# A change to a kernel

A Trainium2 kernel in raw Bass. Each change is traced through the code before it is run; then its result is given, and at the end why.

## The inputs

From the reference program:

~~~python
D_MODEL = 1024
BATCH = 1
SEQ = 256
DEPTH = 1
SSM_EXPAND = 2
SSM_D_INNER = SSM_EXPAND * D_MODEL
SSM_HEAD_DIM = 64
SSM_HEADS = SSM_D_INNER // SSM_HEAD_DIM
SSM_GROUPS = 4
SSM_STATE = 128
SSM_CONV = 4
SSM_CHUNK = 128
SSM_CONV_DIM = SSM_D_INNER + 2 * SSM_GROUPS * SSM_STATE
ATT_HEADS = 16
ATT_HEAD_DIM = 64
ATT_WIDTH = ATT_HEADS * ATT_HEAD_DIM
IDX_HEADS = 8
IDX_HEAD_DIM = 64
TOPK_MAX = 256
Q_BLOCK = 128
NEG_INF = -1e30
MEM_LEN = 256
X_HEADS = 4
X_HEAD_DIM = D_MODEL // X_HEADS
MOE_GROUPS = 4
MOE_EXPERTS_PER_GROUP = 8
MOE_EXPERTS = MOE_GROUPS * MOE_EXPERTS_PER_GROUP
MOE_TOPK = 2
MOE_HIDDEN = 512
EPS = 1e-6
IN_SPLIT_SIZES = (SSM_D_INNER, SSM_CONV_DIM, SSM_HEADS,
                  ATT_WIDTH, ATT_HEAD_DIM, ATT_HEAD_DIM,
                  IDX_HEADS * IDX_HEAD_DIM, IDX_HEAD_DIM, IDX_HEADS,
                  D_MODEL, D_MODEL)
D_IN_PROJ = sum(IN_SPLIT_SIZES)
kernel_name = "hybrid_ssd_dsa_hmoe_block"
~~~

The reference program's inputs, by name, type and shape:

~~~text
x: float32 [1, 256, 1024]
mem: float32 [1, 256, 1024]
norm_mix: float32 [1, 1024]
w_in: float32 [1, 1024, 8936]
conv_w: float32 [1, 3072, 4]
conv_b: float32 [1, 3072]
dt_bias: float32 [1, 32]
a_log: float32 [1, 32]
d_skip: float32 [1, 32]
ssm_norm: float32 [1, 2048]
w_ssm_out: float32 [1, 2048, 1024]
w_att_out: float32 [1, 1024, 1024]
w_mix_out: float32 [1, 1024, 1024]
norm_x: float32 [1, 1024]
norm_mem: float32 [1, 1024]
w_xq: float32 [1, 1024, 1024]
w_xkv: float32 [1, 1024, 2048]
w_xo: float32 [1, 1024, 1024]
norm_moe: float32 [1, 1024]
w_rg: float32 [1, 1024, 4]
b_rg: float32 [1, 4]
w_re: float32 [1, 1024, 32]
b_re: float32 [1, 32]
w_e_gate: float32 [1, 32, 1024, 512]
w_e_up: float32 [1, 32, 1024, 512]
w_e_down: float32 [1, 32, 512, 1024]
norm_final: float32 [1024]
~~~

## The kernel

This version passes the check below. Parts that the changes do not touch are left out, as marked.

~~~python
import concourse.bass as bass
from concourse import mybir
from contextlib import ExitStack
F32 = mybir.dt.float32
F32R = mybir.dt.float32r
I32 = mybir.dt.int32
ACT = mybir.ActivationFunctionType
ALU = mybir.AluOpType
AXX = mybir.AxisListType.X
P = 128
SEQ, D = 256, 1024
NT = SEQ // P
KT = D // P
EPS = 1e-6
D_INNER, N_STATE, N_GROUPS, SSM_HEADS, HEAD = 2048, 128, 4, 32, 64
CONV_K = 4
ATT_HEADS, IDX_HEADS, TOPK = 16, 8, 64
X_HEADS = 4
# ... lines 19 to 25 left out
RING = 5
# ... lines 27 to 34 left out
def hybrid_block(nc, x, mem, norm_mix, w_in, conv_w, conv_b, dt_bias, a_log, d_skip, ssm_norm,
# ... lines 36 to 38 left out
    with ctx:
# ... lines 40 to 44 left out
        KB = 1024
        sizes = (("raw", 40), ("hi", 24), ("zs", 16), ("gates", 16), ("xdt", 16), ("ys", 16), ("bc", 8), ("q", 8),
                 ("x", 8), ("u", 8), ("work", 18), ("misc", 20))
        base = (nc.sbuf_base + 63) // 64 * 64
        at, total = {}, 0
        for region, kb in sizes:
            at[region] = base + total
            total += kb * KB
        ctx.enter_context(nc.sbuf_tensor("arena", [P, (total + 64) // 4], F32))
        def place(name, shape, region, dt=F32, skip=0):
            return nc.alloc_sbuf_tensor_at(name, shape, dt, offset=at[region] + skip)
        raw_w = place("raw_w", [P, RING, UNIT], "raw")
        lo_w = place("lo_w", [P, RING, UNIT], "raw", F32R)
# ... lines 58 to 60 left out
        gates = place("gates", [P, 16, SEQ], "gates")
        xdt = place("xdt", [P, NT, D_INNER], "xdt")
# ... lines 63 to 65 left out
        a_hi = place("a_hi", [P, 8, SEQ], "bc", F32R)
        qT = place("qT", [P, 8, SEQ], "q")
        a_lo = place("a_lo", [P, 8, SEQ], "q", F32R)
        xres = place("xres", [P, NT, D], "x")
        u_lo = place("u_lo", [P, KT, SEQ], "x", F32R)
        u_hi = place("u_hi", [P, KT, SEQ], "u", F32R)
        outb = place("outb", [P, NT, D], "misc")
        homes = (("zs", 0), ("xdt", 0), ("gates", 0), ("ys", 0), ("raw", 16), ("raw", 0), ("raw", 32), ("bc", 0), ("x", 0))
        moe_slot = [place(f"moe{s}", [P, 4096], region, skip=kb * KB) for s, (region, kb) in enumerate(homes)]
        moe_buf = place("moe_buf", [P, 4096], "hi", skip=8 * KB)
        moe_slot = [[t[:, 0:2048], t[:, 2048:4096]] for t in moe_slot + [moe_buf]]
        qiT = place("qiT", [P, 4, SEQ], "misc")
        k2 = place("k2", [P, SEQ], "misc", skip=4 * KB)
        ki2 = place("ki2", [P, SEQ], "misc", skip=5 * KB)
        acs_rows = place("acs_rows", [P, SEQ], "misc", F32R, skip=6 * KB)
        vwdT = place("vwdT", [P, SEQ], "misc", skip=7 * KB)
        dA_four = place("dA_four", [P, NT, 4, SSM_HEADS], "misc", skip=7 * KB)
        isc, selm, dist, caus = (place(n, [P, 384], "misc", skip=8 * KB + 1536 * i)
                                 for i, n in enumerate(("isc", "selm", "dist", "caus")))
        cbm = place("cbm", [P, N_GROUPS, 384], "misc", skip=14 * KB)
        xn_hi = place("xn_hi", [P, NT, KT, P], "misc", F32R)
        xn_lo = place("xn_lo", [P, NT, KT, P], "misc", F32R, skip=8 * KB)
# ... lines 88 to 94 stand in the diff
        iota64 = sb("iota64", [P, CAP])
        prm = sb("prm", [P, 448])
        wr = sb("wr", [P, KT, 36])
        st = sb("st", [P, 480])
        flat_xdt = xdt[:, :, :].rearrange("p a b -> p (a b)")
        flat_ys = ysT[:, :, :].rearrange("p a b -> p (a b)")
        flat_work = work[:, :, :].rearrange("p a b -> p (a b)")
        flat_qi = qiT[:, :, :].rearrange("p a b -> p (a b)")
        xn0 = flat_xdt[:, 0:2048].rearrange("p (i d) -> p i d", i=NT)
        memx = xn0
        memn = flat_xdt[:, 2048:4096].rearrange("p (i d) -> p i d", i=NT)
# ... lines 106 to 112 stand in the diff
        rel = flat_work[:, 1536:1536 + 1536].rearrange("p (n w) -> p n w", n=2)
        prob = work[:, 0:4, :]
        probT = work[:, 4:6, :]
        albi = flat_qi[:, 0:768].rearrange("p (h w) -> p h w", h=2)
        seg = work[:, 0:4, :]
        mdec = work[:, 4:8, :]
        ysq = flat_work[:, 3072:3072 + 1536].rearrange("p (n w) -> p n w", n=6)
        pX = flat_work[:, 0:2048].rearrange("p (n w) -> p n w", n=4)
# ... lines 121 to 144 left out
        xg = place("xg", [P, KT, 4 * CAP], "work", skip=8 * KB)
        y_pair_hi = place("y_pair_hi", [P, 2, 512], "hi", F32R, skip=8 * KB)
        y_pair_lo = place("y_pair_lo", [P, 2, 512], "hi", F32R, skip=12 * KB)
# ... lines 148 to 151 left out
        S = place("S", [P, NT, 4, CAP], "work", F32R)
        ST = [place(f"ST{o}", [P, NT, P], "work", F32R, skip=(2 + o) * KB) for o in range(2)]
        gain_f = flat_work[:, 1024:2048]
        junk = place("junk", [P, 4, 512], "misc", skip=8 * KB)
        rt = flat_work[:, 4096:4608]
        bank = [ctx.enter_context(nc.psum_tensor(f"bank{i}", [P, 512], F32)) for i in range(8)]
        acc_bank = [[bank[0], bank[1]], [bank[6], bank[7]]]
        landed = [sem(f"landed{s}") for s in range(RING)]
# ... lines 160 to 180 left out
        tr_evac = sem("tr_evac")
# ... lines 182 to 201 left out
        r_ready, seg_ready, dec_ready, m_ready, y_ready, y_used = (
            sem(n) for n in ("r_ready", "seg_ready", "dec_ready", "m_ready", "y_ready", "y_used"))
        yg_ready, sq_ready, ssq_mm, ssq_rows = (sem(n) for n in ("yg_ready", "sq_ready", "ssq_mm", "ssq_rows"))
        y_hi_done, y_lo_done = sem("y_hi_done"), sem("y_lo_done")
        pv_lo, mix_ready, mix_hi, mix_lo, xo_lo = (
            sem(n) for n in ("pv_lo", "mix_ready", "mix_hi", "mix_lo", "xo_lo"))
        gn_ms, gn_rstd = sem("gn_ms"), sem("gn_rstd")
        xs_ready, xmx_ready, xexp_done, xpn_ready, xpt_ready, xpt_evac, xo_ready, xo_evac = (
            sem(n) for n in ("xs_ready", "xmx_ready", "xexp_done", "xpn_ready", "xpt_ready", "xpt_evac",
# ... lines 211 to 243 left out
            return s, 16 * (past + each.index(6 * o + off) + 1) + 16 * len(each) * j
        convolved = [f"bc{b}" for b in range(8)] + [f"xs{b}" for b in range(16)]
        conv_and_q = [s for j in range(4) for s in convolved[6 * j:6 * j + 6] + [f"q{2 * j}", f"q{2 * j + 1}"]]
# ... lines 247 to 254 stand in the diff
        by_conv = [s[:2] in ("bc", "xs") for s in steps]
        by_act = [not d and not c for d, c in zip(by_dve, by_conv)]
        CONV_0 = STEP["bc0"]
# ... lines 258 to 264 stand in the diff
        def xt_bank(j, i):
            return bank[6 if (j, i) == (3, 1) else 7]
        def wait_evac(eng, name_or_n):
            n = STEP[name_or_n] if isinstance(name_or_n, str) else name_or_n
            if by_dve[n]:
                eng.wait_ge(evac_dve, sum(by_dve[:n + 1]))
            elif by_conv[n]:
                eng.wait_ge(conv_done, conv_no[steps[n]] + 1)
            else:
                eng.wait_ge(evac_act, sum(by_act[:n + 1]))
        def cols(w, c0, n):
            return w[0, :, c0:c0 + n].rearrange("(p t) n -> p t n", t=KT)
        def rows(w, half, c0):
            return w[0, 512 * half:512 * half + 512, c0:c0 + 512].rearrange("(t p) n -> p t n", p=P)
        conv_and_q_units = [(s.rstrip("0123456789"), {"b": C_B, "x": C_XS, "q": C_Q}[s[0]], int(s.lstrip("bcxsq")) // 2)
                            for s in conv_and_q[::2]]
# ... lines 281 to 288 stand in the diff
                elif kind == "so":
                    units.append((f"so{j}", w[0, :, P * j:P * j + P].rearrange("(t p) n -> p t n", p=P), 16))
                elif kind in ("vx", "mo", "xo"):
                    for half in range(2):
                        src = cols(w, c0 + 512 * j, 512)[:, 4 * half:4 * half + 4, :] if kind == "vx" \
                            else rows(w, half, 512 * j)
                        units.append((f"{kind}{j}{half}", src, 4))
                        LAST_STEP[f"{kind}{j}{half}"] = f"{kind}{j}{half}"
                else:
                    units.append((f"{kind}{j}", cols(w, c0 + 256 * j, 256), KT))
                if kind == "so":
                    LAST_STEP[f"so{j}"] = f"so{j}"
                elif kind not in ("vx", "mo", "xo"):
                    LAST_STEP[f"{kind}{j}"] = f"{kind}{2 * j + 1}"
        UN = {u[0]: n for n, u in enumerate(units)}
        PIECES = [[(0, C_K, HEAD), (HEAD, C_KI, HEAD)],
                  [(SM_V, C_V, HEAD), (SM_WI, C_WI, IDX_HEADS), (SM_DT, C_DT, TM_W - SM_DT)]]
        def unit_len(n):
            return KT * P if n in (UN["kk"], UN["tm"]) else UNIT
        def parts(name):
            n = UN[name]
            return [w[:, 0:unit_len(n)].rearrange("p (t n) -> p t n", t=units[n][2])
                    for w in (hi_w[:, n % HI_RING, :], lo_w[:, n % RING, :])]
        FIRST_STEP = {f"{k}{2 * j}": f"{k}{j}" for k in ("qi", "bc", "xs", "q", "z", "g", "ao", "kx", "qx")
                      for j in range(8) if f"{k}{j}" in UN}
        FIRST_STEP.update({"k": "kk", "tm": "tm"})
        FIRST_STEP.update({f"so{j}": f"so{j}" for j in range(8)})
        FIRST_STEP.update({f"{k}{j}{h}": f"{k}{j}{h}" for k in ("vx", "mo", "xo") for j in range(2) for h in range(2)})
        def landed_value(n):
            return 16 * (n // RING + 1) + (16 * (len(PIECES[n % RING]) - 1) if n % RING < len(PIECES) else 0)
        def wait_low(eng, n):
            eng.wait_ge(lo_done, n + 1)
        def wait_used(eng, n):
            eng.wait_ge(proj_ready, STEP[LAST_STEP[units[n][0]]] + 1)
        block = ctx.enter_context(nc.Block())
        @block.sync
        def _(sp):
            def load_part(s, a, e, w, h):
                t = HID * D // P // w.shape[3]
                src = w[0:1, bass.ds(e, 1), :, :].rearrange("o e (p t) n -> p (o e t) n", p=P)
                src = src[:, t // 2 * h:t // 2 * h + t // 2, :]
                sp.dma_start(moe_slot[s][a][:, :].rearrange("p (t n) -> p t n", t=t // 2), src)\
                    .then_inc(moe_landed[s][a], 16)
            def first_load(g, a):
                load_part(MOE_RING if g == TENTH else turn_of(g), a, 2 * (g // 6) + a, *load_of(g // 6, g % 6))
            small_dmas = [(prow[0:24, :], conv_b[0, :].rearrange("(b p) -> b p", p=P)),
# ... lines 335 to 340 left out
                          (g_mem, norm_mem[0, :].rearrange("(p t) -> p t", t=KT)),
                          (g_x, norm_x[0, :].rearrange("(p t) -> p t", t=KT)),
                          (g_moe, norm_moe[0, :].rearrange("(p t) -> p t", t=KT)),
# ... lines 344 to 348 left out
            for i in range(NT):
                sp.dma_start(xres[:, i, :], x[0, P * i:P * i + P, :]).then_inc(x_tile[i], 16)
            sp.dma_start(g_mix, norm_mix[0, :].rearrange("(p t) -> p t", t=KT)).then_inc(gmix_in, 16)
            for n, (name, src, k) in enumerate(units):
                if n == RING:
                    sp.wait_ge(evac_act, 1)
                    sp.dma_start(k2[HEAD:P, :], k2[0:HEAD, :]).then_inc(k_copied, 16)
                    sp.dma_start(ki2[0:HEAD, :], ki2[HEAD:P, :]).then_inc(k_copied, 16)
                if n >= RING:
                    wait_used(sp, n - RING)
                dst = raw_w[:, n % RING, 0:unit_len(n)].rearrange("p (t n) -> p t n", t=k)
                if n < len(PIECES):
                    for d0, s0, w in PIECES[n]:
                        sp.dma_start(dst[:, :, d0:d0 + w], cols(w_in, s0, w)).then_inc(landed[n], 16)
                else:
                    sp.dma_start(dst, src).then_inc(landed[n % RING], 16)
                if n == 2:
                    for dst, src in small_dmas:
                        sp.dma_start(dst, src).then_inc(prm_in, 16)
                if name == "ao3":
                    sp.wait_ge(y_ready, 16)
                    for i in range(NT):
                        sp.dma_start(memx[:, i, :], mem[0, P * i:P * i + P, :]).then_inc(mem_in, 16)
                if name == "so4":
# ... lines 373 to 388 stand in the diff
                    first_load(4, 1)
# ... lines 390 to 398 stand in the diff
            over_ring(6, 1, raw_slot=1)
            over_ring(7, 1, hi_slot=0)
            over_ring(3, 0, hi_slot=1)
            over_ring(5, 0, raw_slot=2)
            first_load(8, 0)
            first_load(8, 1)
            sp.wait_ge(residual_in, 1)
            sp.wait_ge(xn_lo_done, NT)
            first_load(9, 0)
            for g in range(MOE_RING + 1, MOE_GROUPS):
                turn = turn_of(g) - MOE_RING
                sp.wait_ge(group_used, turn + 1 if turn < TENTH else turn + 2)
                for a in range(2):
                    load_part(turn_of(g) % MOE_RING, a, 2 * (g // 6) + a, *load_of(g // 6, g % 6))
            sp.wait_ge(route_ready, 1)
            n_pass = sp.value_load(n_it[0:1, 1:2], min_val=1, max_val=MAX_PASSES)
            with sp.If(n_pass > 1):
                with sp.Fori(1, n_pass) as r:
                    with sp.Fori(0, PAIRS // 2) as j:
                        for m in range(12):
                            used = m - 9 if m >= 9 else m + 9 - 12 if m < 3 else m - 12
                            sp.wait_ge(group_used, MOE_GROUPS * r + 12 * j + used + 1)
                            for a in range(2):
                                load_part((turn_of(LOOPED) + m) % MOE_RING, a, 4 * j + 2 * (m // 6) + a, *load_of(1, m % 6))
            for i in range(NT):
                sp.wait_ge(f_out, i + 1)
                sp.dma_start(out[0, P * i:P * i + P, 512:1024], outb[:, i, 512:1024]).then_inc(stored, 16)
                sp.wait_ge(f_scaled, i + 1)
                sp.dma_start(out[0, P * i:P * i + P, 0:512], outb[:, i, 0:512]).then_inc(stored, 16)
            sp.wait_ge(stored, 16 * 2 * NT)
# ... lines 429 to 524 left out
        def _(act):
# ... lines 526 to 531 left out
            def split_hi_through(n):
                while split[0] <= min(n, len(units) - 1):
                    m = split[0]
                    act.wait_ge(landed[m % RING], landed_value(m))
# ... lines 536 to 542 left out
            def transposed_hi(dst, between=None):
                for i in range(NT):
                    for q in range(2):
                        g = group[0]
                        act.wait_ge(tr_gain, g + 1)
                        nc.scalar.activation(dst[:, 4 * q:4 * q + 4, P * i:P * i + P],
                                             tr_tmp[:, g % 2, :].rearrange("p (k t) -> p k t", k=4), ACT.Copy)\
                            .then_inc(tr_hi, 1)
                        group[0] += 1
                    if i == 0 and between is not None:
                        split_hi_through(between)
# ... lines 554 to 581 left out
            def evac(name, dst, scale=1.0, src=None):
                n = STEP[name]
                if name in FIRST_STEP:
                    split_hi_through(UN[FIRST_STEP[name]] + 2)
                act.wait_ge(proj_ready, n + 1)
                src = bank[bank_no[n]][:, 0:SEQ] if src is None else src
                nc.scalar.activation(dst, src, ACT.Copy, scale=scale).then_inc(evac_act, 1)
# ... lines 589 to 606 left out
            nc.scalar.activation(st[:, 160:224], st[:, 160:224], ACT.Exp).then_inc(dt_exp, 1)
# ... lines 608 to 622 left out
            def conv_last_tap(n, name):
# ... lines 624 to 629 left out
                nc.scalar.activation(cacc[:, n % 4, :], bank[bank_no[STEP[name]]][:, 0:SEQ], ACT.Identity,
                                     scale=cw[:, 3, ch:ch + 1], bias=cbias[:, ch:ch + 1]).then_inc(conv_tap, 1)
# ... lines 632 to 635 left out
            def xt_out(j, i):
                act.wait_ge(xt_ready, 2 * j + i + 1)
                nc.scalar.activation(xdt[:, i, 512 * j:512 * j + 512], xt_bank(j, i)[:, :], ACT.Copy).then_inc(xt_evac, 1)
# ... lines 639 to 669 left out
            def values_hi(b):
                act.wait_ge(pv_ready, b + 1)
                nc.scalar.activation(a_hi[:, b, :], bank[6 + b % 2][:, 0:SEQ], ACT.Copy).then_inc(pv_evac, 1)
# ... lines 673 to 692 left out
            def gated_hi(b):
                act.wait_ge(yg_ready, b + 1)
                nc.scalar.activation(y_hi[:, b, :], ysT[:, b, :], ACT.Copy, scale=sgain[:, b:b + 1])\
                    .then_inc(y_hi_done, 1)
            def decays(b):
                for h in (2 * b, 2 * b + 1):
                    act.wait_ge(seg_ready, h + 1)
                    sg = seg[:, h % 4, :]
                    nc.scalar.activation(sg, sg, ACT.Exp).then_inc(dec_ready, 1)
            decays(0)
            split_hi_through(UN["g0"] + 2)
            values_hi(7)
            decays(1)
            evac("g0", gates[:, 0, :])
            wait_evac(act, "z15")
            nc.scalar.activation(zs[:, :, :], zs[:, :, :], ACT.Silu).then_inc(zsilu, 1)
            evac("g1", gates[:, 1, :])
            decays(2)
            for b in range(2, 16):
                evac(f"g{b}", gates[:, b, :])
# ... lines 713 to 717 left out
            split_hi_through(UN["ao0"] + 2)
# ... lines 719 to 722 left out
            nc.scalar.activation(gates[:, 8:16, :], gates[:, 8:16, :], ACT.Sigmoid).then_inc(gsig, 1)
            gated_hi(14)
            gated_hi(15)
            nc.scalar.activation(gates[:, 0:8, :], gates[:, 0:8, :], ACT.Sigmoid).then_inc(gsig, 1)
            split_hi_through(UN["ao1"] + 2)
            act.wait_ge(mem_in, 32)
            norm_stats(1, memx, memn, between=UN["ao2"] + 2)
            act.wait_ge(gn_ms, 1)
            nc.scalar.activation(rs_bc, rs_bc, ACT.Sqrt).then_inc(gn_rstd, 1)
            split_hi_through(UN["ao3"] + 2)
            transposed_hi(u_hi)
            for b in range(8):
                split_hi_through(UN[f"so{b}"] + 2)
                if b >= 1:
                    act.wait_ge(mix_ready, b)
# ... lines 738 to 744 stand in the diff
            def mem_values(c):
# ... lines 746 to 773 stand in the diff
                act.wait_ge(rstd_done, 6 + i)
                nc.scalar.activation(xn_hi[:, i, :, :], xres[:, i, :].rearrange("p (c k) -> p k c", k=KT), ACT.Copy,
                                     scale=st[:, 14 + i:15 + i]).then_inc(xn_hi_done, 1)
            act.wait_ge(rexp_in, 1)
            nc.scalar.activation(rt[:, 80:88], rt[:, 80:88], ACT.Exp).then_inc(rexp_done, 1)
            act.wait_ge(rexp_in, 2)
            nc.scalar.activation(rt[:, 256:320], rt[:, 256:320], ACT.Exp).then_inc(rexp_done, 1)
            act.wait_ge(rl_ready, NT)
            act.dma_start(gain_f, norm_final.rearrange("(o d) -> o d", o=1).to_broadcast([P, D]))\
# ... lines 783 to 809 left out
            for i in range(NT):
                act.wait_ge(f_gained, i + 1)
                act.wait_ge(f_rstd, i + 1)
                nc.scalar.activation(outb[:, i, 0:512], outb[:, i, 0:512], ACT.Copy, scale=st[:, 136 + i:137 + i])\
                    .then_inc(f_scaled, 1)
        @block.vector
        def _(dve):
# ... lines 817 to 823 left out
            def split_lo_through(n):
                while split[0] <= min(n, len(units) - 1):
                    m = split[0]
                    split[0] += 1
                    w = unit_len(m)
                    dve.wait_ge(hi_done, m + 1)
                    tt(lo_w[:, m % RING, 0:w], raw_w[:, m % RING, 0:w], hi_w[:, m % HI_RING, 0:w].bitcast(F32),
                       ALU.subtract).then_inc(lo_done, 1)
# ... lines 832 to 843 left out
            def columns_of(i, gain, hiT, loT, tiles=1):
                def low(i, q, g):
                    dve.wait_ge(tr_hi, g + 1)
                    blk = (slice(None), slice(4 * q, 4 * q + 4), slice(P * i, P * i + P))
                    tt(loT[blk], tr_tmp[:, g % 2, :].rearrange("p (k t) -> p k t", k=4), hiT[blk].bitcast(F32),
                       ALU.subtract).then_inc(tr_evac, 1)
                before = None
                for ii in range(i, i + tiles):
                    for q in range(2):
                        g = group[0]
                        dve.wait_ge(tr_ready, g + 1)
                        if g >= 2:
                            dve.wait_ge(tr_evac, g - 1)
# ... lines 857 to 865 left out
            def rows_turned(c, i):
                g = group[0]
                dve.wait_ge(tr_ready, g + 1)
                nc.vector.tensor_copy(tT[:, 4 * c:4 * c + 4, P * i:P * i + P],
                                      bank[2 + g % 2][:, :].rearrange("p (k t) -> p k t", k=4)).then_inc(tr_evac, 1)
# ... lines 871 to 953 left out
            def softmax_in(b):
# ... lines 955 to 963 left out
                for a in range(2):
# ... lines 965 to 967 left out
                    last = nc.vector.tensor_reduce(out=st[:, c + 2 * a + 1:c + 2 * a + 2], in_=pb[:, 128:384],
                                                   axis=AXX, op=ALU.max, negate=True)
# ... lines 970 to 1024 left out
            def exponents(b):
# ... lines 1026 to 1030 left out
                for a in range(2):
# ... lines 1032 to 1036 left out
                    ts_(sg[:, 256:384], rr[:, 128:256], bias3[:, 2, h:h + 1], 0.0, ALU.add, ALU.min)\
                        .then_inc(seg_ready, 1)
# ... lines 1039 to 1055 left out
            def att_gate(b):
# ... lines 1057 to 1060 left out
                tt(gates[:, 8 + b, :], bank[n % 2][:, 0:SEQ], gates[:, 8 + b, :], ALU.mult).then_inc(evac_dve, 1)
            for b in range(8):
# ... lines 1063 to 1072 left out
                if b == 5:
                    columns_of(0, g_mem, u_hi, m_lo)
                if b == 7:
                    columns_of(1, g_mem, u_hi, m_lo)
            dve.wait_ge(gn_rstd, 1)
            dve.wait_ge(gsig, 2)
            for b in range(8):
                n = STEP[f"so{b}"]
                split_lo_through(UN[f"so{b}"] + 2)
                link(tt(gates[:, b, :], gates[:, b, :], rs_bc, ALU.mult))
# ... lines 1083 to 1088 left out
                tt(m, bank[n % 2][:, 0:SEQ], gates[:, b, :], ALU.mult).then_inc(evac_dve, 1)
                wait_evac(dve, n)
                tt(m, m, gates[:, 8 + b, :], ALU.add).then_inc(mix_ready, 1)
                dve.wait_ge(mix_hi, b + 1)
                tt(a_lo[:, b, :], m, a_hi[:, b, :].bitcast(F32), ALU.subtract).then_inc(mix_lo, 1)
            def residual_add(prefix, c, i):
# ... lines 1095 to 1098 left out
                split_lo_through(UN[f"{prefix}00"] + 3 + 2 * c + i)
# ... lines 1100 to 1104 left out
            def residual_and_norm(prefix, nn, dst):
                split_lo_through(UN[f"{prefix}00"] + 2)
                for c in range(2):
                    for i in range(NT):
                        residual_add(prefix, c, i)
                for i in range(NT):
                    wait_evac(dve, f"{prefix}1{i}")
# ... lines 1112 to 1136 stand in the diff
                    dve.wait_ge(xexp_done, n + 1)
                    link(nc.vector.reciprocal(st[:, 120 + n:121 + n], st[:, 112 + n:113 + n]))
                    pb = pX[:, 2 * (h % 2) + i, 0:256]
                    ts_(pb, pb, st[:, 120 + n:121 + n], None, ALU.mult).then_inc(xpn_ready, 1)
            def cross_turned(h):
                dve.wait_ge(xpt_ready, h + 1)
                if h >= 2:
                    dve.wait_ge(xo_ready, h - 1)
                half = slice(256 * (h % 2), 256 * (h % 2) + 256)
# ... lines 1146 to 1160 stand in the diff
            for i in range(NT):
                rows_turned(0, i)
            residual_add("xo", 1, 0)
            inverse_mean_of_rows(3, 0)
            residual_add("xo", 1, 1)
# ... lines 1166 to 1174 left out
            def rows_lo(i):
                dve.wait_ge(xn_hi_done, i + 1)
                stt(xn_lo[:, i, :, :], xres[:, i, :].rearrange("p (c k) -> p k c", k=KT), st[:, 14 + i:15 + i],
# ... lines 1178 to 1193 left out
            link(nc.vector.tensor_reduce(out=gmx, in_=glog, axis=AXX, op=ALU.max))
            link(tt(oh_g, glog, over(gmx, GROUPS), ALU.is_equal))
            link(tt(oh_g, oh_g, rev4.unsqueeze(1).to_broadcast([P, NT, GROUPS]), ALU.mult))
            link(nc.vector.tensor_reduce(out=tmp2, in_=oh_g, axis=AXX, op=ALU.max))
# ... lines 1198 to 1218 left out
            nc.vector.tensor_reduce(out=most, in_=bank[5][:, 64:96], axis=AXX, op=ALU.max).then_inc(counts_read, 1)
# ... lines 1220 to 1304 left out
        def _(pe):
            mm, tp = nc.tensor.matmul, nc.tensor.transpose
            group = [0]
            def use_unit(name):
                wait_low(pe, UN[name])
                return parts(name)
            def product(dst, left, right, first, last):
                mm(dst, left[0], right[0], start=first, stop=False)
                mm(dst, left[0], right[1], start=False, stop=False)
                return mm(dst, left[1], right[0], start=False, stop=last)
            u_parts, m_parts, a_parts, y_parts = (u_hi, u_lo), (u_hi, m_lo), (a_hi, a_lo), (y_hi, y_lo)
            def transposes_of(xn, i, split=True):
                pe.wait_ge(xn_ready, group[0] // 2 + 1)
                for q in range(2):
                    g = group[0]
                    if g >= 2:
                        pe.wait_ge(tr_gain if split else tr_evac, g - 1)
                    for k in range(4):
                        last = tp(bank[2 + g % 2][:, P * k:P * k + P], xn[:, i, 4 * q + k::KT], ident[:, :])
                    last.then_inc(tr_ready, 1)
                    group[0] += 1
            def transposes(xn):
                for i in range(NT):
                    transposes_of(xn, i)
# ... lines 1329 to 1334 left out
            def fm_step(name, w, c0, act_parts, nk=KT):
                b = bank_of(name)
                for k in range(nk):
                    last = product(b[:, 0:SEQ], [x[:, k, c0:c0 + P] for x in w], [x[:, k, :] for x in act_parts],
                                   k == 0, k == nk - 1)
                last.then_inc(proj_ready, 1)
            def tm_steps(prefix, c, act_parts, sem=None, halves=None, between=None):
# ... lines 1342 to 1351 stand in the diff
                        for k in range(4):
                            last = product(banks[i][:, :], [x[:, 4 * half + k, P * i:P * i + P] for x in act_parts],
                                           [x[:, k, :] for x in w], half == 0 and k == 0, half == 1 and k == 3)
                        if half == 1:
                            last.then_inc(proj_ready, 1)
# ... lines 1357 to 1363 left out
            for k in range(KT):
                mm(b[:, 0:SEQ], hi[:, k, :], u_hi[:, k, :], start=(k == 0), stop=False)
            pe.wait_ge(tr_evac, 4)
            for k in range(KT):
                mm(b[:, 0:SEQ], hi[:, k, :], u_lo[:, k, :], start=False, stop=False)
            wait_low(pe, UN["kk"])
            for k in range(KT):
                last = mm(b[:, 0:SEQ], lo[:, k, :], u_hi[:, k, :], start=False, stop=(k == KT - 1))
            last.then_inc(proj_ready, 1)
            fm_step("tm", use_unit("tm"), 0, u_parts)
            def parameters_turned():
# ... lines 1375 to 1378 left out
                mm(bank[5][:, 0:16], sel2[:, :], drow[:, :], start=True, stop=True).then_inc(prm_tr, 1)
            def two_heads(q, k, b):
                for lo, hi in ((0, P), (P, SEQ)):
                    for a in range(2):
                        h = slice(64 * a, 64 * a + 64)
                        last = mm(bank[4 + a][:, lo:lo + hi], q[h, b, lo:hi], k[h, 0:hi], start=True, stop=True)
# ... lines 1385 to 1393 left out
            for b in range(4):
                if b % 2 == 0:
                    w = use_unit(f"qi{b // 2}")
                fm_step(f"qi{b}", w, P * (b % 2), u_parts)
# ... lines 1398 to 1423 left out
            def x_turned(j, i):
                pe.wait_ge(conv_silu, 8 + 4 * (j + 1))
                if (j, i) == (3, 1):
                    pe.wait_ge(acs_done, 3)
                elif 2 * j + i:
                    pe.wait_ge(xt_evac, 2 * j + i)
                for c in range(4):
                    last = tp(xt_bank(j, i)[:, P * c:P * c + P], ysT[:, 4 * j + c, P * i:P * i + P], ident[:, :])
                last.then_inc(xt_ready, 1)
# ... lines 1433 to 1490 left out
            def cumsum_rows(b):
                if b < 2:
                    pe.wait_ge(sc_used, 16)
                else:
                    pe.wait_ge(seg_ready, 2 * (b - 1))
                for a in range(2):
                    left = head_sel[:, 2 * b + a:2 * b + a + 1].to_broadcast([P, P])
                    last = mm(bank[4 + b % 2][:, 256 * a:256 * a + 256], left, acs_rows[:, :], start=True, stop=True)
                last.then_inc(r_ready, 1)
            def sum_squares(j):
                pe.wait_ge(sq_ready, 4 * j + 4)
                for a in range(4):
                    last = mm(bank[2][32 * a:32 * a + 32, 0:SEQ], ones[:, 0:32], ysq[:, (4 * j + a) % 6, :],
# ... lines 1504 to 1507 left out
            for b in range(16):
                if b + 1 < 16:
                    cumsum_rows(b + 1)
                if b % 2 == 0:
                    w = use_unit(f"g{b // 2}")
                fm_step(f"g{b}", w, P * (b % 2), u_parts)
# ... lines 1514 to 1520 left out
                for a in range(2):
                    h = 2 * b + a
                    last = weighted_sum(bank[6 + b % 2][64 * a:64 * a + 64, :], xdt[:, 0, HEAD * h:HEAD * h + HEAD],
                                        xdt[:, 1, HEAD * h:HEAD * h + HEAD], mdec[:, 2 * ((b + 1) % 2) + a, :])
# ... lines 1525 to 1527 left out
            for b in range(8):
                if b % 2 == 0:
                    w = use_unit(f"ao{b // 2}")
                fm_step(f"ao{b}", w, P * (b % 2), a_parts)
                if b == 1:
                    sum_squares(3)
                if b == 2:
                    pe.wait_ge(ssq_rows, 1)
                    mm(bank[2][:, SEQ:2 * SEQ], ones[:, :], rs_bc, start=True, stop=True).then_inc(ssq_mm, 1)
                if b == 4:
                    pe.wait_ge(gn_ms, 1)
                    transposes_of(memn, 0)
                if b == 6:
                    transposes_of(memn, 1)
            pe.wait_ge(y_lo_done, 16)
# ... lines 1543 to 1574 stand in the diff
                    pe.wait_ge(xpt_evac, h - 1)
                for m in range(2):
                    for i in range(NT):
                        last = tp(bank[2 + h % 2][:, 256 * m + P * i:256 * m + P * i + P],
                                  pX[:, 2 * (h % 2) + i, P * m:P * m + P], ident[:, :])
                last.then_inc(xpt_ready, 1)
            def x_values(h):
                pe.wait_ge(xpt_evac, h + 1)
                if h < 2:
                    pe.wait_ge(y_used, 16)
                else:
                    pe.wait_ge(xo_lo, h - 1)
                for c in range(2):
                    f0 = 256 * h + P * c
                    for m in range(2):
# ... lines 1590 to 1604 stand in the diff
                pe.wait_ge(tr_evac, g - 1)
                for k in range(4):
                    last = tp(bank[2 + g % 2][:, P * k:P * k + P], xres[:, i, 512 * c + P * k:512 * c + P * k + P], ident[:, :])
                last.then_inc(tr_ready, 1)
                group[0] += 1
            def router_logits(c, i):
                pe.wait_ge(tr_evac, 13 + 2 * c + i)
                for k in range(4 * c, 4 * c + 4):
# ... lines 1613 to 1619 stand in the diff
                rows_turned(1, i)
            for c in range(2):
                for i in range(NT):
                    router_logits(c, i)
            def residual_sum(i, c):
                return mm(acc_bank[i][c][:, :], ident[:, :], xres[:, i, 512 * c:512 * c + 512], start=True,
# ... lines 1626 to 1630 left out
            mm(bank[5][:, 0:32], tri[:, :], m_t[:, 0, :], start=True, stop=True)
            mm(bank[5][:, 32:64], ones[:, :], m_t[:, 0, :], start=True, stop=False)
            mm(bank[5][:, 32:64], tri[:, :], m_t[:, 1, :], start=False, stop=True)
            mm(bank[5][:, 64:96], ones[:, :], m_t[:, 0, :], start=True, stop=False)
            mm(bank[5][:, 64:96], ones[:, :], m_t[:, 1, :], start=False, stop=True).then_inc(rpos, 1)
            residual_sum(1, 1).then_inc(residual_in, 1)
            def gather(turn, b0=2):
                pe.wait_ge(m_sel, turn + 1)
                for q in range(4):
                    if q >= 2:
                        pe.wait_ge(m_xg, 4 * turn + q - 1)
                    for k in (2 * q, 2 * q + 1):
                        for i in range(NT):
                            for part in (xn_hi, xn_lo):
                                last = mm(bank[b0 + q % 2][:, 256 * (k % 2):256 * (k % 2) + 256], part[:, i, k, :], S[:, i, :, :],
                                          start=(i == 0 and part is xn_hi), stop=(i == NT - 1 and part is xn_lo))
                    last.then_inc(m_gath, 1)
            def first_gather():
                pe.wait_ge(m_sel, 1)
                pe.wait_ge(xn_hi_done, NT)
                for part in (xn_hi, xn_lo):
                    if part is xn_lo:
                        pe.wait_ge(xn_lo_done, NT)
                    for q in range(4):
                        if part is xn_hi and q == 3:
                            pe.wait_ge(counts_read, 1)
                        for k in (2 * q, 2 * q + 1):
                            for i in range(NT):
                                last = mm(bank[FIRST_ROWS[q]][:, 256 * (k % 2):256 * (k % 2) + 256], part[:, i, k, :], S[:, i, :, :],
                                          start=(part is xn_hi and k % 2 == 0 and i == 0),
                                          stop=(part is xn_lo and k % 2 == 1 and i == NT - 1), skip_group_check=True)
                        if part is xn_lo:
                            last.then_inc(m_gath, 1)
            def first_layer(ps, where, off, o, rows_at=None):
                for h in range(2):
# ... lines 1666 to 1668 left out
                    for k in range(KT // 2 * h, KT // 2 * h + KT // 2):
# ... lines 1670 to 1768 left out
~~~

## The check

Each version is built for the chip and then run in the instruction-level simulator with its race detector on. The run must end, and the outputs must be finite and agree with the reference within bounds. A version can fail by a data race, a semaphore race, a deadlock, NaN or inf, wrong values, a read of memory that it has not written, or a refusal by the build. The simulator fills memory that was never written with NaN and refuses most reads of bytes that still belong to an earlier tile.

## Change 1, to the kernel above

~~~diff
--- before.py
+++ after.py
@@ -88,7 +88,7 @@
         comb_all = place("comb_all", [P, NT, MAX_PASSES * EXPERTS], "misc", skip=16 * KB)
         small_tm = sb("small_tm", [P, NT, TM_W])
         work = place("work", [P, 12, 384], "work")
-        m_lo = place("m_lo", [P, KT, SEQ], "work", F32R, skip=6 * KB)
+        m_lo = place("m_lo", [P, KT, SEQ], "xdt", F32R)
         ident = sb("ident", [P, P])
         tri = sb("tri", [P, P])
         ones = sb("ones", [P, P])
@@ -106,7 +106,7 @@
         kxT = place("kxT", [P, KT, SEQ], "misc")
         vx = place("vx", [P, NT, D], "misc", skip=8 * KB)
         xn1 = flat_ys[:, 2048:4096].rearrange("p (i d) -> p i d", i=NT)
-        qxT = place("qxT", [P, KT, SEQ], "u")
+        qxT = place("qxT", [P, KT, SEQ], "gates", skip=8 * KB)
         xn2 = place("xn2", [P, NT, D], "work", skip=8 * KB)
         tT = flat_work[:, 0:2048].rearrange("p (k t) -> p k t", k=KT)
         cacc = flat_work[:, 3584:4608].rearrange("p (n w) -> p n w", n=4)
@@ -247,8 +247,8 @@
         steps = (["k", "tm"] + [f"qi{b}" for b in range(4)] + conv_and_q
                  + [f"z{b}" for b in range(16)]
                  + [f"g{b}" for b in range(16)] + [f"ao{b}" for b in range(8)] + [f"so{b}" for b in range(8)]
-                 + [f"kx{b}" for b in range(8)] + [f"mo{c}{i}" for c in range(2) for i in range(NT)]
-                 + [f"vx{c}{i}" for c in range(2) for i in range(NT)] + [f"qx{b}" for b in range(8)]
+                 + [f"kx{b}" for b in range(4)] + [f"mo{c}{i}" for c in range(2) for i in range(NT)]
+                 + [f"kx{b}" for b in range(4, 8)] + ["vx00", "vx01"] + [f"qx{b}" for b in range(8)] + ["vx10", "vx11"]
                  + [f"xo{c}{i}" for c in range(2) for i in range(NT)])
         STEP = {s: n for n, s in enumerate(steps)}
         by_dve = [s[:2] in ("ao", "so", "mo", "xo") for s in steps]
@@ -258,7 +258,7 @@
         conv_no = {s: n for n, s in enumerate(convolved)}
         bank_no = [(n - CONV_0) % 4 if CONV_0 <= n < STEP["z0"] else n % 2 for n in range(len(steps))]
         def score_bank(h, i):
-            return bank[(4, 5, 0, 1)[2 * (h % 2) + i]]
+            return bank[4 + h % 2][:, SEQ * i:SEQ * i + SEQ]
         CB_AFTER = {"q3": (0, 1), "xs8": (2, 3)}
         XT_AFTER = {"xs5": [(0, 0)], "xs7": [(0, 1)], "xs9": [(1, 0)], "q5": [(1, 1)], "xs13": [(2, 0)], "xs15": [(2, 1)],
                     "q7": [(3, 0), (3, 1)]}
@@ -281,8 +281,9 @@
         units, LAST_STEP = [("kk", None, KT), ("tm", None, KT)], {"kk": "k", "tm": "tm"}
         for kind, w, c0, n in (("qi", w_in, C_QI, 2), *[(kind, w_in, c0, (j, j + 1)) for kind, c0, j in conv_and_q_units],
                                ("z", w_in, C_Z, 8), ("g", w_in, C_GS, 8), ("ao", w_att_out, 0, 4),
-                               ("so", w_ssm_out, 0, 8), ("kx", w_xkv, 0, 4), ("mo", w_mix_out, 0, 2),
-                               ("vx", w_xkv, D, 2), ("qx", w_xq, 0, 4), ("xo", w_xo, 0, 2)):
+                               ("so", w_ssm_out, 0, 8), ("kx", w_xkv, 0, (0, 2)), ("mo", w_mix_out, 0, 2),
+                               ("kx", w_xkv, 0, (2, 4)), ("vx", w_xkv, D, (0, 1)), ("qx", w_xq, 0, 4),
+                               ("vx", w_xkv, D, (1, 2)), ("xo", w_xo, 0, 2)):
             for j in range(*n) if isinstance(n, tuple) else range(n):
                 if kind == "ao":
                     units.append((f"ao{j}", w[0, :, 256 * j:256 * j + 256].rearrange("(t p) n -> p t n", p=P), 8))
@@ -373,16 +374,14 @@
                     sp.wait_ge(proj_ready, STEP["g15"] + 1)
                     for i in range(NT):
                         sp.dma_start(xres[:, i, :], x[0, P * i:P * i + P, :]).then_inc(x_in, 16)
-                if name == "mo00":
+                if n == UN["so7"] + RING:
                     first_load(0, 0)
                     first_load(0, 1)
                     sp.wait_ge(tr_ready, 8)
-                    first_load(1, 0)
                     first_load(1, 1)
                 if name == "vx00":
                     sp.wait_ge(mix_ready, 8)
                     first_load(2, 0)
-                    first_load(2, 1)
                 if name == "xo00":
                     sp.wait_ge(tr_ready, 12)
                     first_load(4, 0)
@@ -390,9 +389,12 @@
             def over_ring(g, a, raw_slot=None, hi_slot=None):
                 wait_used(sp, max(n for n in range(len(units)) if raw_slot == n % RING or hi_slot == n % HI_RING))
                 first_load(g, a)
+            wait_used(sp, UN["vx11"])
+            first_load(1, 0)
+            first_load(9, 1)
             over_ring(5, 1, raw_slot=3)
-            sp.wait_ge(xs_ready, NT * X_HEADS)
-            first_load(9, 1)
+            sp.wait_ge(xs_ready, X_HEADS)
+            first_load(2, 1)
             over_ring(7, 0, raw_slot=4)
             over_ring(6, 0, raw_slot=0)
             over_ring(3, 1, hi_slot=2)
@@ -738,7 +740,7 @@
                     nc.scalar.activation(a_hi[:, b - 1, :], mix_tmp[:, (b - 1) % 2, :], ACT.Copy).then_inc(mix_hi, 1)
             act.wait_ge(mix_ready, 8)
             nc.scalar.activation(a_hi[:, 7, :], mix_tmp[:, 1, :], ACT.Copy).then_inc(mix_hi, 1)
-            for b in range(8):
+            for b in range(4):
                 evac(f"kx{b}", kxT[:, b, :])
             split_hi_through(UN["mo00"] + 2)
             norm_stats_by_tile("mo", 2, xn1)
@@ -746,28 +748,34 @@
                 for i in range(NT):
                     n = STEP[f"vx{c}{i}"]
                     evac(f"vx{c}{i}", vx[:, i, 512 * c:512 * c + 512], src=bank[n % 2][:, :])
+            for b in range(4, 7):
+                evac(f"kx{b}", kxT[:, b, :])
+            transposed_hi(a_hi)
+            evac("kx7", kxT[:, 7, :])
             mem_values(0)
-            transposed_hi(a_hi)
-            mem_values(1)
-            for b in range(8):
-                evac(f"qx{b}", qxT[:, b, :], scale=(D // X_HEADS) ** -0.5)
             def cross_hi(h):
                 act.wait_ge(xo_ready, h + 1)
                 nc.scalar.activation(a_hi[:, 2 * h:2 * h + 2, :], bank[6 + h % 2][:, :].rearrange("p (c t) -> p c t", c=2),
                                      ACT.Copy).then_inc(xo_evac, 1)
-            for h in range(X_HEADS):
+            def cross_exps(h):
                 for i in range(NT):
                     n = NT * h + i
-                    act.wait_ge(xmx_ready, n + 1)
+                    act.wait_ge(xmx_ready, h + 1)
                     if h >= 2:
                         act.wait_ge(xpt_ready, h - 1)
-                    nc.scalar.activation(pX[:, 2 * (h % 2) + i, 0:256], score_bank(h, i)[:, 0:256], ACT.Exp,
+                    nc.scalar.activation(pX[:, 2 * (h % 2) + i, 0:256], score_bank(h, i), ACT.Exp,
                                          bias=st[:, 104 + n:105 + n],
                                          accum_out=st[:, 112 + n:113 + n]).then_inc(xexp_done, 1)
-                if h >= 2:
-                    cross_hi(h - 2)
-            cross_hi(X_HEADS - 2)
-            cross_hi(X_HEADS - 1)
+            for b in range(8):
+                evac(f"qx{b}", qxT[:, b, :], scale=(D // X_HEADS) ** -0.5)
+                if b in (2, 4, 6):
+                    cross_exps(b // 2 - 1)
+            cross_hi(0)
+            cross_exps(3)
+            cross_hi(1)
+            mem_values(1)
+            cross_hi(2)
+            cross_hi(3)
             split_hi_through(UN["xo00"] + 2)
             norm_stats_by_tile("xo", 3, xn2)
             for i in range(NT):
@@ -1112,25 +1120,21 @@
                     r = inverse_mean_of_rows(nn, i)
                     dve.wait_ge(rstd_done, 2 * nn + i)
                     ts_(dst[:, i, :], xres[:, i, :], r, None, ALU.mult).then_inc(xn_ready, 1)
-            for j in range(4):
-                split_lo_through(UN[f"kx{j}"] + 2)
+            split_lo_through(UN["mo00"] + 1)
             dve.wait_ge(x_in, 32)
             residual_and_norm("mo", 2, xn1)
-            split_lo_through(UN["vx10"])
+            split_lo_through(UN["vx01"])
             columns_of(0, g_x, a_hi, a_lo, NT)
-            split_lo_through(UN["qx0"])
-            for j in range(4):
-                split_lo_through(UN[f"qx{j}"] + 2)
+            split_lo_through(UN["qx2"])
             def cross_lo(h):
                 dve.wait_ge(xo_evac, h + 1)
                 tt(a_lo[:, 2 * h:2 * h + 2, :], bank[6 + h % 2][:, :].rearrange("p (c t) -> p c t", c=2),
                    a_hi[:, 2 * h:2 * h + 2, :].bitcast(F32), ALU.subtract).then_inc(xo_lo, 1)
             def cross_max(h):
-                for i in range(NT):
-                    n = NT * h + i
-                    dve.wait_ge(xs_ready, n + 1)
-                    nc.vector.tensor_reduce(out=st[:, 104 + n:105 + n], in_=score_bank(h, i)[:, 0:256], axis=AXX,
-                                            op=ALU.max, negate=True).then_inc(xmx_ready, 1)
+                dve.wait_ge(xs_ready, h + 1)
+                nc.vector.tensor_reduce(out=st[:, 104 + NT * h:104 + NT * h + NT],
+                                        in_=bank[4 + h % 2][:, :].rearrange("p (i t) -> p i t", i=NT), axis=AXX,
+                                        op=ALU.max, negate=True).then_inc(xmx_ready, 1)
             def cross_probs(h):
                 for i in range(NT):
                     n = NT * h + i
@@ -1146,15 +1150,26 @@
                 nc.vector.tensor_copy(pXT[:, :, half], bank[2 + h % 2][:, :].rearrange("p (m t) -> p m t", m=2))\
                     .then_inc(xpt_evac, 1)
             cross_max(0)
-            for h in range(X_HEADS):
-                if h + 1 < X_HEADS:
-                    cross_max(h + 1)
-                cross_probs(h)
-                cross_turned(h)
-                if h >= 2:
-                    cross_lo(h - 2)
-            cross_lo(X_HEADS - 2)
-            cross_lo(X_HEADS - 1)
+            cross_probs(0)
+            split_lo_through(UN["qx3"])
+            cross_max(1)
+            cross_probs(1)
+            split_lo_through(UN["vx10"])
+            cross_turned(0)
+            cross_max(2)
+            cross_probs(2)
+            split_lo_through(UN["vx11"])
+            cross_turned(1)
+            cross_max(3)
+            cross_lo(0)
+            cross_probs(3)
+            cross_lo(1)
+            cross_turned(2)
+            split_lo_through(UN["xo00"])
+            cross_turned(3)
+            cross_lo(2)
+            split_lo_through(UN["xo01"])
+            cross_lo(3)
             split_lo_through(UN["xo00"] + 2)
             residual_add("xo", 0, 0)
             residual_add("xo", 0, 1)
@@ -1342,10 +1357,10 @@
                 banks = {}
                 for half in range(2):
                     w = use_unit(f"{prefix}{c}{half}")
+                    if half == 1 and between is not None:
+                        between()
                     if sem is not None:
                         pe.wait_ge(sem, halves[half])
-                    if half == 1 and between is not None:
-                        between()
                     for i in range(NT):
                         if half == 0:
                             banks[i] = bank_of(f"{prefix}{c}{i}")
@@ -1543,32 +1558,31 @@
             for b in range(8):
                 w = use_unit(f"so{b}")
                 fm_step(f"so{b}", w, 0, y_parts, 16)
+            def cross_keys(b):
+                fm_step(f"kx{b}", use_unit(f"kx{b // 2}"), P * (b % 2), m_parts)
             pe.wait_ge(tr_evac, 8)
-            for b in range(8):
-                if b % 2 == 0:
-                    w = use_unit(f"kx{b // 2}")
-                fm_step(f"kx{b}", w, P * (b % 2), m_parts)
+            for b in range(4):
+                cross_keys(b)
             for c in range(2):
                 tm_steps("mo", c, a_parts, mix_lo, (4, 8))
+            for b in range(4, 7):
+                cross_keys(b)
+            transposes(xn1)
+            cross_keys(7)
             tm_steps("vx", 0, m_parts)
-            transposes(xn1)
-            tm_steps("vx", 1, m_parts)
-            pe.wait_ge(tr_evac, 12)
-            for b in range(8):
-                if b % 2 == 0:
-                    w = use_unit(f"qx{b // 2}")
-                fm_step(f"qx{b}", w, P * (b % 2), a_parts)
-            wait_evac(pe, "qx7")
+            def cross_queries(b):
+                fm_step(f"qx{b}", use_unit(f"qx{b // 2}"), P * (b % 2), a_parts)
             def x_scores(h):
+                wait_evac(pe, f"qx{2 * h + 1}")
+                if h < 2:
+                    pe.wait_ge(seg_ready, 32)
+                else:
+                    pe.wait_ge(xexp_done, NT * (h - 1))
                 for i in range(NT):
-                    if h < 2:
-                        pe.wait_ge(seg_ready, 32)
-                    else:
-                        pe.wait_ge(xexp_done, NT * (h - 2) + i + 1)
                     for c in range(2):
-                        last = mm(score_bank(h, i)[:, 0:256], qxT[:, 2 * h + c, P * i:P * i + P], kxT[:, 2 * h + c, :],
+                        last = mm(score_bank(h, i), qxT[:, 2 * h + c, P * i:P * i + P], kxT[:, 2 * h + c, :],
                                   start=(c == 0), stop=(c == 1))
-                    last.then_inc(xs_ready, 1)
+                last.then_inc(xs_ready, 1)
             def x_turned(h):
                 pe.wait_ge(xpn_ready, NT * (h + 1))
                 if h >= 2:
@@ -1590,15 +1604,28 @@
                         last = mm(bank[6 + h % 2][:, 256 * c:256 * c + 256], vx[:, m, f0:f0 + P],
                                   pXT[:, m, 256 * (h % 2):256 * (h % 2) + 256], start=(m == 0), stop=(m == 1))
                 last.then_inc(xo_ready, 1)
+            pe.wait_ge(tr_evac, 12)
+            cross_queries(0)
+            cross_queries(1)
+            cross_queries(2)
             x_scores(0)
+            cross_queries(3)
+            cross_queries(4)
             x_scores(1)
-            for h in range(X_HEADS):
-                x_turned(h)
-                if h + 2 < X_HEADS:
-                    x_scores(h + 2)
-                if h >= 1:
-                    x_values(h - 1)
-            x_values(X_HEADS - 1)
+            x_turned(0)
+            cross_queries(5)
+            cross_queries(6)
+            x_scores(2)
+            x_turned(1)
+            x_values(0)
+            cross_queries(7)
+            x_values(1)
+            x_turned(2)
+            x_scores(3)
+            tm_steps("vx", 1, m_parts)
+            x_turned(3)
+            wait_evac(pe, "vx11")
+            x_values(2)
             def rows_turned(c, i):
                 g = group[0]
                 wait_evac(pe, f"xo{c}{i}")
@@ -1613,7 +1640,7 @@
                     last = mm(bank[4 + i][:, 0:36], tT[:, k, P * i:P * i + P], wr[:, k, :], start=(k == 0), stop=(k == KT - 1))
                 if c == 1:
                     last.then_inc(rl_ready, 1)
-            tm_steps("xo", 0, a_parts, xo_lo, (2, 4))
+            tm_steps("xo", 0, a_parts, xo_lo, (2, 4), between=lambda: x_values(3))
             tm_steps("xo", 1, a_parts, xo_lo, (2, 4), between=lambda: [rows_turned(0, i) for i in range(NT)])
             pe.wait_ge(xexp_done, 8)
             for i in range(NT):
~~~

### Trace

1. Hunks in order.
   - `m_lo` moves from work+6K to xdt+0 (8 KB).
   - `qxT` moves from `u` to gates+8K.
   - Steps and units are reordered: kx0-3, mo, kx4-7, vx0x, qx0-7, vx1x, xo.
   - `score_bank` becomes two 256-column halves of bank 4 or 5.
   - SP moves `first_load(1,0)`, `(2,1)` and `(9,1)`.
   - ACT interleaves `cross_exps` with the qx evacuations and moves `mem_values(1)` late.
   - DVE makes one `cross_max` per head and explicit lo splits.
   - In `tm_steps`, `between` runs before the `sem` wait.
   - PE interleaves queries, scores, turns and values, and puts `x_values(3)` inside xo.

2. Unit numbers: kk0, tm1, qi 2-3, conv/q 4-19, z 20-27, g 28-35, ao 36-39, so 40-47, kx0-1 48-49, mo 50-53, kx2-3 54-55, vx00/01 56-57, qx 58-61, vx10/11 62-63, xo 64-67. The trigger `n == UN["so7"] + RING` is 52. Step parity still pairs banks 0 and 1. ACT evacuates kx4..7, vx00, vx01, qx0..7, vx10, vx11, which is step order, so the `evac_act` prefix counts stay true. PE issues `proj_ready` in that order too.

3. `m_lo` over `memx`, both xdt bytes 0-8191. Could m_lo be written while memx is still read? `low` writes only after `dve.wait_ge(tr_hi, g + 1)`. ACT raises that count in `transposed_hi(u_hi)`, after `norm_stats(1, memx, ...)` has covered both tiles. PE reads `memn`, the upper 8 KB. DVE's scaling of memx into memn is in left-out lines. If it covers both tiles before b == 5, the `tr_hi` wait closes it too, since ACT raises `tr_hi` only after waiting for DVE's later `tr_gain`; the printed lines show no fault. The old xdt reader is PE, and the memx DMA waits `y_ready, 16`.

4. MoE loads over the moved buffers.
   - Slot 1 half 0 is xdt lower. Its load follows `wait_used(sp, UN["vx11"])`, and vx1 is the last `m_parts` use.
   - Half 1 is memn and still waits `tr_ready, 8`.
   - The hi-slot loads for group 3 show that it is the tenth-slot case, so group 9 has slot 8: half 0 is `x`, half 1 is `u`. `u` now holds only `u_hi`, last read by vx1, which is waited for.
   - `first_load(2,1)` covers gates upper, which is qxT. It waits `xs_ready, X_HEADS` = 4, one increment per head, so all scores have completed.

5. First write of `qxT`: gates[8+b] is last read by the DVE add that raises `mix_ready`. ACT passed `act.wait_ge(mix_ready, 8)` long before qx0. Closed.

6. The over_ring waits: raw slot 3 has last unit 63, slot 4 has 64, slot 0 has 65, hi slot 2 has 65, raw 1 and hi 0 have 66, hi 1 and raw 2 have 67. Each wait covers the last tenant. `a_hi`/`a_lo` (group 8) are loaded after unit 67 is used.

7. Ring around mo. DVE splits lo 51, then 52; `residual_add` asks for 53, 54, 55, 56. A hi slot needs unit n-3 used: 51 needs kx1, 52 needs kx3, 53 needs mo00, 56 needs mo11. PE reaches kx3 without mo units, and mo c=0 needs only 50 and 51. ACT's kx6 evacuation asks for hi 57, needing kx5, already evacuated. DVE's `split_lo_through(UN["vx01"])` needs hi 57, supplied before `transposed_hi(a_hi)`. PE issues kx6 before the transposes, so ACT can reach that call. kx7 needs only kx5's evacuation. No cycle.

8. First heads. vx0 needs lo 56 and 57, both present. `evac vx00` and `vx01` bring hi 58 and 59; qx0 brings 60, needing vx01 used. DVE gets lo 60 and stops at `xs_ready` 1. PE does q0, q1, q2 and waits for qx1's evacuation before `x_scores(0)`. ACT evacuates qx2 after hi 61 (needs qx1), then waits `xmx_ready` 1, met. PE q3 and q4 use units 59 and 60. `x_scores(1)` needs qx3 evacuated, which follows exps(0). Closed.

9. Middle. DVE lo 61 has hi 61. ACT at qx4 splits hi 62 (needs qx3), then exps(1). DVE lo 62; `cross_turned(0)` needs `x_turned(0)`, which needs `xpn_ready` 2. PE q5, q6, scores(2): xexp_done >= 2, so bank 4 is no longer read. ACT at qx6 splits hi 63; exps(2) needs `xpt_ready` 1. DVE lo 63 follows probs(2). `x_turned(1)` has xpn 4, and values(0) has xpt_evac 1.

10. Tail. q7, values(1), turned(2) (xpn 6), scores(3) (qx7 evacuated, xexp 4). ACT does hi(0) on xo_ready 1, exps(3) on xmx 4, hi(1). DVE does max(3), lo(0), probs(3), lo(1), turned(2). Does `split_lo_through(UN["xo00"])` block? Hi 64 comes with evac vx10 and needs qx7 used; PE runs vx1 with lo 62 and 63 done. Hi 65 comes with evac vx11. `x_turned(3)` follows, then values(2) on xo_lo 1.

11. `x_values(3)` inside xo c=0: half 0 waits xo_lo 2, which DVE reached. Half 1 takes `use_unit("xo01")`, lo 65, split before `cross_lo(3)`. Then `between()` raises xo_ready 4, giving cross_hi(3), cross_lo(3) and xo_lo 4. With the old order, the wait for 4 would precede its own producer; the swap closes that. For c=1, `rows_turned(0, i)` merely moves ahead of a wait already met.

12. Data hazards. Does `cross_hi(0)` overwrite `a_hi` under queries? It follows ACT's qx7 evacuation, so all queries have finished. vx columns 0-511 feed heads 0-1 and were evacuated before qx0; heads 2-3 follow `wait_evac(pe, "vx11")`. pX halves are reused only after `xpt_ready` h-1. pXT halves wait on xo_ready h-1.

13. PSUM. Tile 0's group ends before tile 1's `start`, which per the Trainium skill's PSUM page clears bits and leaves data, so the shared bank is sound. DVE reads only after both tiles (single `xs_ready`), ACT only after DVE's max, and PE returns after both exps. Bank 6/7 reuse waits xo_lo h-1. Row turns reach banks 2/3 after xo's DVE evacuation, which follows cross_turned(3). Router logits in bank 5 follow tr_evac 13, which follows probs(3) and its xexp_done 8.

14. Operands: the reduce takes [P,2,256] fp32 from one PSUM bank into two SBUF columns 104+2h, matching bias `104 + n`. Legal.

15. No fault is found. The riskiest new access is m_lo over memx, closed for ACT by the `tr_hi` wait, and for DVE by the same wait if the scaling in unseen lines comes before b == 5; next is the xo half-1 chain, closed by the moved `between()`. The expectation is a pass.

Verdict before the run: it passes the check (chance of passing: 88 in 100).

### Result

The version passed the check. It also gave the right result on a Trainium2 chip.

## Why change 1 passed

A near version failed with a data race:

~~~text
PsumBankConflict: PSUM bank conflict (core 0): DVE READ(bank4) and the earlier PE WRITE(bank4) both use PSUM bank 4, partitions 0-31, and nothing orders them: the earlier instruction is PE instruction #3010 and engine DVE is only synchronized with PE instructions through #3008.
Prior Instruction I-6977 :  PE Matmult out=[dt.float32@bank4_set+256:[[512, 128], [1, 256]]] in=[dt.float32@kxT_92_set+256:[[2048, 128], [1, 256]], dt.float32@qxT_94_set+384:[[2048, 128], [1, 128]]] start_tensor_calc=False stop_tensor_calc=True tile_size=(128, 128) tile_position=(0, 0)  update:S[xs_ready]++1
[cut]
~~~

From that version to this one:

~~~diff
--- before.py
+++ after.py
@@ -394,5 +394,5 @@
             first_load(9, 1)
             over_ring(5, 1, raw_slot=3)
-            sp.wait_ge(xs_ready, NT * X_HEADS)
+            sp.wait_ge(xs_ready, X_HEADS)
             first_load(2, 1)
             over_ring(7, 0, raw_slot=4)
@@ -761,5 +761,5 @@
                 for i in range(NT):
                     n = NT * h + i
-                    act.wait_ge(xmx_ready, n + 1)
+                    act.wait_ge(xmx_ready, h + 1)
                     if h >= 2:
                         act.wait_ge(xpt_ready, h - 1)
@@ -1132,9 +1132,8 @@
                    a_hi[:, 2 * h:2 * h + 2, :].bitcast(F32), ALU.subtract).then_inc(xo_lo, 1)
             def cross_max(h):
-                for i in range(NT):
-                    n = NT * h + i
-                    dve.wait_ge(xs_ready, n + 1)
-                    nc.vector.tensor_reduce(out=st[:, 104 + n:105 + n], in_=score_bank(h, i), axis=AXX,
-                                            op=ALU.max, negate=True).then_inc(xmx_ready, 1)
+                dve.wait_ge(xs_ready, h + 1)
+                nc.vector.tensor_reduce(out=st[:, 104 + NT * h:104 + NT * h + NT],
+                                        in_=bank[4 + h % 2][:, :].rearrange("p (i t) -> p i t", i=NT), axis=AXX,
+                                        op=ALU.max, negate=True).then_inc(xmx_ready, 1)
             def cross_probs(h):
                 for i in range(NT):
@@ -1576,13 +1575,13 @@
             def x_scores(h):
                 wait_evac(pe, f"qx{2 * h + 1}")
+                if h < 2:
+                    pe.wait_ge(seg_ready, 32)
+                else:
+                    pe.wait_ge(xexp_done, NT * (h - 1))
                 for i in range(NT):
-                    if h < 2:
-                        pe.wait_ge(seg_ready, 32)
-                    else:
-                        pe.wait_ge(xexp_done, NT * (h - 2) + i + 1)
                     for c in range(2):
                         last = mm(score_bank(h, i), qxT[:, 2 * h + c, P * i:P * i + P], kxT[:, 2 * h + c, :],
                                   start=(c == 0), stop=(c == 1))
-                    last.then_inc(xs_ready, 1)
+                last.then_inc(xs_ready, 1)
             def x_turned(h):
                 pe.wait_ge(xpn_ready, NT * (h + 1))
~~~

The easiest place to break was `score_bank`. It now puts both query tiles of a head in one bank, `bank[4 + h % 2][:, SEQ * i:SEQ * i + SEQ]`, where each tile had its own bank before. In `x_scores` the `last.then_inc(xs_ready, 1)` stands after the tile loop, and `cross_max` waits `xs_ready, h + 1` before one reduce over both halves. ACT then waits `xmx_ready, h + 1`. PE refills the bank only after `xexp_done, NT * (h - 1)`, that is, after both exponentials of head h - 2.

The near version incremented per tile and reduced each half at `n + 1`. Its message names a DVE read of bank 4 against PE #3010, with DVE synchronized only through #3008. The write is at `bank4_set+256` with `qxT` offset 384 and `kxT` offset 256, which is head 0, tile 1, c = 1. #3008 is then likely the second matmul of tile 0. Nothing ordered DVE's read of tile 0's half with PE's filling of tile 1's half.

The deciding rule is in the message and in the Trainium skill's PSUM page: two engines must be ordered by bank and quadrant, disjoint columns included. By that page the near version could collide on the chip, if the two accesses overlap in time (not run).

The trace in hindsight. Step 13 decided it with "DVE reads only after both tiles (single `xs_ready`)"; the near version's message confirms that this increment is what matters. One count in step 13 is true but looser than the code: "Router logits in bank 5 follow tr_evac 13". Bank 5 is tile i = 1, whose wait is `13 + 2 * c + i` = 14 for c = 0; 13 belongs to bank 4. Both still follow the exponentials. Step 15 ranked `m_lo` over `memx` as the riskiest access and did not name the shared score bank. Step 3 left the scaling of `memx` to left-out lines; the pass settles that doubt for the simulator, and the correct chip result agrees. The unit, ring and semaphore counts of steps 2 and 6 to 11 recount correctly.

To carry over. When tiles that had separate PSUM banks are packed into halves of one bank, check that the reader's wait covers the last matmul into the whole bank and that the next write waits for every reader of it, since disjoint columns do not separate engines.
